# A change to a kernel

A Trainium2 kernel in raw Bass. Each change is traced through the code before it is run; then its result is given, and at the end why.

## The inputs

From the reference program:

~~~python
D_MODEL = 1024
BATCH = 1
SEQ = 256
DEPTH = 2
PLE_DIM = 256
HEAD_DIM = 64
SB_WIDTH = D_MODEL // 4
SB_HEADS = SB_WIDTH // HEAD_DIM
MLA_WIDTH = D_MODEL // 2
MLA_HEADS = MLA_WIDTH // HEAD_DIM
MLA_NOPE_DIM = 64
MLA_ROPE_DIM = 32
MLA_V_DIM = HEAD_DIM
MLA_Q_RANK = 384
MLA_KV_RANK = 256
CONV_WIDTH = D_MODEL // 4
CONV_K = 3
MIX_WIDTH = SB_WIDTH + MLA_WIDTH + CONV_WIDTH
IN_SIZES = (SB_WIDTH, SB_WIDTH, SB_WIDTH,
            MLA_Q_RANK, MLA_KV_RANK, MLA_ROPE_DIM,
            CONV_WIDTH, CONV_WIDTH, CONV_WIDTH)
IN_WIDTH = sum(IN_SIZES)
D_FF = 2816
Q_BLOCK = 128
ROPE_BASE = 10000.0
EPS = 1e-6
NEG_INF = -1e30
GRID_W = 64
CTX_LEN = 256
N_MIXERS = 4
ROPE_THETA = 10000.0
NORM_EPS = 1e-6
NEG_INF_2 = -1e30
DA_HEADS = D_MODEL // (2 * HEAD_DIM)
DA_V_DIM = 2 * HEAD_DIM
SWA_HEADS = D_MODEL // HEAD_DIM
SWA_KV_HEADS = 4
SWA_WINDOW = 128
GA_HEADS = D_MODEL // HEAD_DIM
GA_KV_HEADS = 4
NA_HEADS = D_MODEL // HEAD_DIM
NA_ROWS = 8
NA_COLS = 16
N_GROUPS = 4
def setup_inputs(seed=0):
    out = dict(first_inputs(seed))
    for name, value in second_inputs(seed + 1).items():
        if name != "x":
            out[name + "_2"] = value
    return out
def setup_inputs(seed=0):
    import zlib
    import numpy as np
    out = dict(_drawn_inputs(seed))
    spreads = {}
    factors = {'g_mla_q': 6.288,
     'g_mla_kv': 4.125,
     'g_ffn2_post': 2.867,
     'g_ple_pre': 3.799,
     'mod_b_2': 4.044,
     'norm1_g_2': 8.0,
     'norm2_g_2': 8.0,
     'a_lam_2': 5.555,
     'a_subln_g_2': 8.0,
     'b_sink_2': 8.0,
     'moe_router_g_b_2': 8.0,
     'moe_router_e_b_2': 8.0,
     'final_g_2': 2.887}
    for name, (base, spread) in spreads.items():
        noise = np.random.default_rng([zlib.crc32(name.encode()), seed]).standard_normal(out[name].shape)
        drawn = base * np.exp(spread * noise) if base else spread * noise
        out[name] = jnp.asarray(drawn.astype(out[name].dtype))
    for name, factor in factors.items():
        out[name] = (out[name] * factor).astype(out[name].dtype)
    return out
~~~

## The kernel

This version passes the check below. Parts that the changes do not touch are left out, as marked.

~~~python
from contextlib import ExitStack
import numpy as np
import concourse.bass as bass
from concourse import mybir
F32 = mybir.dt.float32
I32 = mybir.dt.int32
ALU = mybir.AluOpType
ACT = mybir.ActivationFunctionType
AX = mybir.AxisListType.X
ENG = mybir.EngineType
P = 128
D = 1024
KT = D // P
S = 256
# ... lines 15 to 32 left out
    def up(self, *what):
        self.count[1] += self.each
        self.table[(self.name,) + what] = self.count[1]
        return self.sem, self.each
    def at(self, *what):
        return self.sem, self.known[(self.name,) + what] if self.known else 1
# ... lines 39 to 41 left out
    def last(self):
        return self.sem, self.n
# ... lines 44 to 46 left out
    "pe_project": "pr_tile pr_rot kv_block", "pe_values": "v_tile", "pe_attend": "sc_done tw_turned av_done", "pe_out": "o_turned out_tile",
# ... lines 48 to 114 left out
    at, where = 0, {}
# ... lines 116 to 121 left out
class Kernel:
# ... lines 123 to 130 left out
        self.ps = stack.enter_context(nc.psum_tensor("ps", [P, 8, BANK], F32))
# ... lines 132 to 151 left out
    def first_memory(self):
# ... lines 153 to 207 left out
        tmp = [t[:, 0, 0:P] for t in (self.cvb, self.cvc, self.cvh)]
# ... lines 209 to 221 left out
        at = self.offset
# ... lines 223 to 251 left out
        self.h2 = self.take(KT, 2 * S)
        self.Q, self.K, self.V = (self.take(KT, 2 * S) for _ in range(3))
# ... lines 254 to 258 left out
        self.pr2 = self.take(2, 2 * BANK)
        self.at = self.take(2, 4 * P)
# ... lines 261 to 282 left out
        at = (i * DEPTH + l) * KT
        return self.cols[:, at:at + KT]
    def gain_mla(self, l):
        at = P
        return self.cols[:, at + l * 3:at + l * 3 + 3], self.cols[:, at + 6 + l * 2:at + 6 + l * 2 + 2]
    def conv_w(self, l, i, j):
        at = P + 10 + (l * 3 + i) * 2 + j
        return self.cols[:, at:at + 1]
    def mod_col(self, l, which, k, s):
        at = l * 48 + which * 8 + k
# ... lines 293 to 304 left out
    for i, (dst, parts) in enumerate(k.rows):
# ... lines 306 to 353 left out
    V, s = k.nc.vector, k.s
# ... lines 355 to 367 left out
    V, s = k.nc.vector, k.s
# ... lines 369 to 372 left out
    V, s = k.nc.vector, k.s
# ... lines 374 to 381 left out
    V, s = k.nc.vector, k.s
# ... lines 383 to 390 left out
    V, s, t, R = k.nc.vector, k.s, k.rope_t, slice(0, P)
# ... lines 392 to 439 left out
        last = pe.matmul(k.ps[:, 0, 0:S], k.c["ones"], k.sq[:, t, :], start=(t == 0), stop=(t == 7))
    last.then_inc(*s["post_summed"].up(l, name))
def dve_post_norm(k, l, name, y, gain):
    V, s, r = k.nc.vector, k.s, k.rscale[:, 0:S]
# ... lines 444 to 507 left out
    V, s, r = k.nc.vector, k.s, k.rscale[:, S:2 * S]
# ... lines 509 to 574 left out
def sp_latent_part(k, l, i):
# ... lines 576 to 579 left out
    w, n, at, width = ((uq, 3, 0, 64), (uq, 3, 64, 32), (ukv, 2, 0, 64), (ukv, 2, 64, 64))[i]
    dst = (k.uq, k.uq_turned, k.uk, k.uv)[i].rearrange("p t (h w) -> p t h w", h=8)
# ... lines 582 to 584 left out
def pe_ffn(k, l, f):
    pe, s, ps = k.nc.tensor, k.s, k.ps
# ... lines 587 to 611 left out
    def chunk(c):
# ... lines 613 to 669 left out
        free = {"P1": s["hid_done"].at(l, f, last_chunk, "11"), "P6": u.at(l, f, last_chunk, "u2"), "P7": u.at(l, f, last_chunk - 1, "12"), "P5": u.at(l, f, last_chunk - 1, "21"),
                "P3": u.at(l, f, last_chunk, "12"), "P4": u.at(l, f, last_chunk, "21")}
# ... lines 672 to 702 left out
        last = pe.matmul(k.ps[:, MOD_BANK, n:n + 1], k.sq[:, 0, n * P:(n + 1) * P], k.c["ones"][:, 0:1], start=True, stop=True, skip_group_check=True)
# ... lines 704 to 716 left out
def pe_modulate(k, l, m, slot, bank):
# ... lines 718 to 720 left out
    for t in (0, 2, 4, 6, 1, 3, 5, 7):
        g = t // 2
        last = pe.matmul(k.ps[32 * g:32 * g + 32, bank, :], k.cs[:, t, :], k.mslots[slot][:, t, :], start=(t % 2 == 0), stop=(t % 2 == 1),
                         tile_position=(0, 32 * g), skip_group_check=True)
# ... lines 725 to 729 left out
        last = pe.matmul(k.ps[:, bank, at + 2 * q:at + 2 * q + 2], row[:, q * P:(q + 1) * P], k.c["sel"], start=True, stop=True, skip_group_check=True)
    last.then_inc(*s["mod_turned"].up(l, m))
def dve_modulation_out(k, l, m, bank, at):
    V, s = k.nc.vector, k.s
    V.wait_ge(*s["mod_turned"].at(l, m))
    to = l * 48 + m * 4
# ... lines 736 to 738 left out
    act, s, ps = k.nc.scalar, k.s, k.ps
# ... lines 740 to 812 left out
    V, s = k.nc.vector, k.s
# ... lines 814 to 818 left out
    V, s = k.nc.vector, k.s
# ... lines 820 to 827 left out
    V, s = k.nc.vector, k.s
# ... lines 829 to 851 left out
    V, s = k.nc.vector, k.s
# ... lines 853 to 864 left out
    V, s, sq = k.nc.vector, k.s, k.sq
# ... lines 866 to 870 left out
def dve_ffn(k, l, f):
    V, s, ps = k.nc.vector, k.s, k.ps
# ... lines 873 to 887 left out
    def chunk(c):
# ... lines 889 to 944 left out
    last = CHUNKS - 1
# ... lines 946 to 966 left out
        V.tensor_scalar(k.diag[:, n, :], k.c["ident"], k.rpost[:, n:n + 1], None, ALU.mult).then_inc(*s["y_diag"].up(l, f, n))
# ... lines 968 to 976 left out
    half, n = HALF_OF[name], IN_AT[name][1]
# ... lines 978 to 985 left out
def sp_mixer(k, l):
# ... lines 987 to 990 left out
        at, n = IN_AT[name]
        sp.dma_start(mixer_weight(k, name), win[:, l * KT:(l + 1) * KT, at:at + n]).then_inc(*s[f"arrive{HALF_OF[name]}"].up("in", l, name))
    def load_out(i):
        half = (2, 3, 0, 1)[i]
# ... lines 995 to 1013 left out
    for d in (0, D // 2):
        sp.dma_start(rows[:, l * n:(l + 1) * n, d:d + D // 2], k.zeros.unsqueeze(1).broadcast_to([P, n, D // 2])).then_inc(*s["zeroed"].up(l, d))
# ... lines 1016 to 1025 left out
def pe_mixer(k, l):
    pe, s, c, ps, h = k.nc.tensor, k.s, k.c, k.ps, k.h
# ... lines 1028 to 1035 left out
    for t in range(KT):
        pe.wait_ge(*s["made"].at(l, "mix", t))
# ... lines 1038 to 1047 left out
        last = product("cq", j, k.banks(4, 2, S)[:, j, :], k.hu)
# ... lines 1049 to 1056 left out
        last = pe.matmul(ps[r, 7, 0:S], w[:, t, 256:288], h[:, t, :], start=(t % 2 == 0), stop=(t % 2 == 1), tile_position=(0, 32 * (t // 2)), skip_group_check=True)
# ... lines 1058 to 1060 left out
        last = pe.matmul(ps[:, 5, 0:S], c["ones"], k.sq[:, t, :], start=(t == 0), stop=(t == 2), skip_group_check=True)
# ... lines 1062 to 1067 left out
        last = pe.matmul(ps[:, 2 + hd % 2, (hd // 2) * P:(hd // 2 + 1) * P], k.sbk[r, hd // 2, P:S], k.sbq[r, hd // 2, P:S],
                         start=True, stop=True, skip_group_check=True)
# ... lines 1070 to 1072 left out
        last = pe.matmul(ps[:, 6, 0:S], c["ones"], k.sq[:, 3 + t, :], start=(t == 0), stop=(t == 1), skip_group_check=True)
# ... lines 1074 to 1105 left out
        last = pe.matmul(ps[ROPE, TURN_BANKS[2], i * S:(i + 1) * S], c[m], k.kr, start=True, stop=True, tile_position=(0, 64), skip_group_check=True)
# ... lines 1107 to 1147 left out
        at = 2 * (hd % 2) + hd // 2
        pe.matmul(ps[o, 3, (hd // 2) * S:(hd // 2 + 1) * S], k.sbv[:, 0, hd * 64:(hd + 1) * 64], az[:, at, 0:S], start=(hd // 2 == 0), stop=False, skip_group_check=True)
        last = pe.matmul(ps[o, 3, (hd // 2) * S + P:(hd // 2 + 1) * S], k.sbv[:, 1, hd * 64:(hd + 1) * 64], az[:, at, S:S + P],
                         start=False, stop=True, skip_group_check=True)
    last.then_inc(*on.up(l, "sb_out"))
    for g in range(6):
# ... lines 1154 to 1158 left out
        last.then_inc(*on.up(l, "turned", g))
    pe.wait_ge(*s["mx_act"].at(l, "cvh"))
    pe.wait_ge(*s["mx_act"].at(l, "ysb"))
    pe.wait_ge(*s["mx_act"].at(l, "turned", 5))
    pe.wait_ge(*s["mx_dve"].at(l, "turned", 4))
# ... lines 1164 to 1167 left out
        last = pe.matmul(ps[o, b, col + P:col + S], k.v[:, 1, hd * 64:(hd + 1) * 64], k.pt[:, hd, S:S + P], start=False, stop=True, skip_group_check=True)
# ... lines 1169 to 1181 left out
def act_mixer(k, l):
    act, s, ps = k.nc.scalar, k.s, k.ps
    up, on = s["mx_act"], s["mx_pe"]
# ... lines 1185 to 1211 left out
    for dst, banks, name in ((k.qh, Q_BANKS, "qh"), (k.kh, K_BANKS, "kh")):
        act.wait_ge(*on.at(l, name, 1))
        for i in range(2):
            last = act.activation(every_other(dst, 1, i), k.banks(banks[1], 1, S)[64 * i:64 * i + 64, :, :], ACT.Copy)
# ... lines 1216 to 1231 left out
    for g in (1, 3, 5):
        act.wait_ge(*on.at(l, "turned", g))
        act.activation(turned_home(k, g), k.banks(SCORE_BANKS[g], 1, S if g < 4 else P), ACT.Copy).then_inc(*up.up(l, "turned", g))
# ... lines 1235 to 1242 left out
def dve_mixer(k, l):
    V, s, c, ps = k.nc.vector, k.s, k.c, k.ps
    up, on = s["mx_dve"], s["mx_pe"]
    r2 = k.rscale[:, S:2 * S].unsqueeze(1).broadcast_to([P, 2, S])
# ... lines 1247 to 1253 left out
    V.tensor_tensor(k.cq, k.banks(4, 2, S)[:, 0:3, :], k.rscale[:, S:2 * S].unsqueeze(1).broadcast_to([P, 3, S]), ALU.mult).then_inc(*up.up(l, "cq"))
# ... lines 1255 to 1267 left out
    V.tensor_tensor(lg, lg, c["sb_neg"].unsqueeze(1).broadcast_to([P, 4, S + P]), ALU.mult).then_inc(*up.up(l, "lg"))
    V.wait_ge(*s["mx_product"].at(l, "c"))
    V.tensor_copy(k.cvc, k.banks(0, 1, S)).then_inc(*up.up(l, "cvc"))
    for dst, banks, name in ((k.qh, Q_BANKS, "qh"), (k.kh, K_BANKS, "kh")):
        V.wait_ge(*on.at(l, name, 0))
        for i in range(2):
            last = V.tensor_copy(every_other(dst, 0, i), k.banks(banks[0], 1, S)[64 * i:64 * i + 64, :, :])
        last.then_inc(*up.up(l, name, 0))
    R = ROPE
    s2, c2 = (t.unsqueeze(1).broadcast_to([P, 2, S]) for t in (k.sin, k.cos))
# ... lines 1278 to 1282 left out
    for i in range(4):
        r = slice(32 * i, 32 * i + 32)
        last = V.tensor_tensor(k.qh[R, :, :].rearrange("p (r i) s -> p r i s", r=2)[:, :, i, :], t1[r, :, :], t2[r, :, :], ALU.add)
# ... lines 1286 to 1291 left out
    V.tensor_tensor(k.kh[R, :, :], kr.unsqueeze(1).broadcast_to([32, 8, S]), t1.unsqueeze(1).broadcast_to([32, 8, S]), ALU.add).then_inc(*up.up(l, "k_rope"))
# ... lines 1293 to 1296 left out
    V.tensor_tensor(az, az, c["sb_add"].unsqueeze(1).broadcast_to([P, 4, S + P]), ALU.add).then_inc(*up.up(l, "sb_logits"))
    scale = float((64 + 32) ** -0.5)
    for g in range(7):
        if g < 6:
# ... lines 1301 to 1304 left out
            V.scalar_tensor_tensor(sc, src, scale, mask.unsqueeze(1).broadcast_to([P, n, w]), ALU.mult, ALU.add).then_inc(*up.up(l, "scaled", g))
# ... lines 1306 to 1309 left out
        if g > 0:
# ... lines 1311 to 1316 left out
            V.tensor_tensor(sc, sc, sm.unsqueeze(2).broadcast_to([P, n, w]), ALU.mult).then_inc(*up.up(l, "probs", g - 1))
    for g in (0, 2, 4):
        V.wait_ge(*on.at(l, "turned", g))
        V.tensor_copy(turned_home(k, g), k.banks(SCORE_BANKS[g], 1, S if g < 4 else P)).then_inc(*up.up(l, "turned", g))
# ... lines 1321 to 1372 left out
def sp_query_weights(k, i):
    sp, s = k.nc.sync, k.s
    sp.dma_start(k.qweights[i], columns(k.a["a_w_qkv_2"][0], 512 * i)).then_inc(*s[f"slot{i}"].up("chunk", i))
def pe_ple(k, l):
    pe, s, ps = k.nc.tensor, k.s, k.ps
# ... lines 1378 to 1386 left out
    for t in range(KT):
        pe.wait_ge(*s["made"].at(l, "ple", t))
# ... lines 1389 to 1396 left out
    for t in range(2):
        for i in range(2):
            last = pe.transpose(ps[:, 2, i * S + t * P:i * S + (t + 1) * P], k.pin[:, t, i * P:(i + 1) * P], k.c["ident"])
# ... lines 1400 to 1431 left out
def dve_ple(k, l):
    V, s = k.nc.vector, k.s
# ... lines 1434 to 1437 left out
    for b in range(2):
        V.wait_ge(*s["ple_product"].at(l, "gate", b))
        V.tensor_tensor(k.e[:, 2 * b:2 * b + 2, :], k.banks(b, 1, S), k.rscale[:, S:2 * S].unsqueeze(1).broadcast_to([P, 2, S]), ALU.mult).then_inc(*s["ple_scaled"].up(l, b))
# ... lines 1441 to 1470 left out
def act_context_shifts(k):
    act, s = k.nc.scalar, k.s
    for t in range(KT):
        H = k.h2[:, t, S:2 * S]
        act.wait_ge(*s["t_normed"].at("a0", t, 1))
        act.activation(H, H, ACT.Identity, bias=k.mod_col(0, 0, t, 1)).then_inc(*s["t_made"].up("a0", t, 1))
def pe_context_queries(k, tiles):
    pe, s = k.nc.tensor, k.s
    free = [s["ple_scaled"].at(1, 1), s["ple_gated"].at(1, 2), s["ple_gated"].at(1, 3), s["ple_done"].at(1, 0), s["ple_done"].at(1, 1), s["ple_done"].at(1, 2),
            s["c_out"].at(0), s["c_out"].at(1)]
    for j in tiles:
        if j % 4 == 0:
            pe.wait_ge(*s[f"slot{j // 4}"].at("chunk", j // 4))
        if j == 0:
            pe.wait_ge(*s["t_made"].at("a0", KT - 1, 1))
        pe.wait_ge(*free[j])
        for t in range(KT):
            last = pe.matmul(k.ps[:, CONTEXT_BANKS[j], 0:S], k.qweights[j // 4][:, t, j % 4 * P:(j % 4 + 1) * P], k.h2[:, t, S:2 * S],
# ... lines 1489 to 1497 left out
def sp_chunk(k, n, slot, src, *before):
# ... lines 1499 to 1502 left out
    dst = k.slots2[slot][:, 0:width].rearrange("p (a b) -> p a b", a=src.shape[1])
    sp.dma_start(dst, src).then_inc(*s[f"slot{slot}"].up("chunk", n))
def chunk_view(k, slot, width):
    return k.slots2[slot][:, 0:KT * width].rearrange("p (k f) -> p k f", k=KT)
def columns(w, at, n=512):
# ... lines 1508 to 1515 left out
def act_modulated(k, tag, which, l, streams):
# ... lines 1517 to 1521 left out
    for t in range(KT):
        for st in streams:
            H = k.h2[:, t, st * S:(st + 1) * S]
            act.wait_ge(*s["t_normed"].at(tag, t, st))
            act.activation(H, H, ACT.Identity, bias=k.mod_col(l, which, t, st)).then_inc(*s["t_made"].up(tag, t, st))
def dve_modulated(k, tag, which, l, streams):
    V, s = k.nc.vector, k.s
# ... lines 1529 to 1531 left out
        at = l * 48 + which * 8 + 8
# ... lines 1533 to 1538 left out
    for t in range(KT):
        for st in streams:
            c = slice(st * S, (st + 1) * S)
            V.scalar_tensor_tensor(k.h2[:, t, c], k.x[:, t, c], k.lnA[:, st, t:t + 1], r[:, c], ALU.mult, ALU.mult).then_inc(*s["t_normed"].up(tag, t, st))
def pe_project(k, tag, first, slots, ntok, tiles, dup=False, made=None, behind=None):
    pe, s = k.nc.tensor, k.s
    def rotate(j):
        pe.wait_ge(*s["pr_copied"].at(tag, j))
        if j >= 2:
            pe.wait_ge(*s["pr_sin"].at(tag, j - 2))
        elif behind:
            pe.wait_ge(*s["pr_sin"].at(behind, 6 + j))
        pe.matmul(k.ps[:, 4 + j % 2, 0:S], k.c["rotx"], k.pr2[:, j % 2, 0:S], start=True, stop=True, skip_group_check=True).then_inc(*s["pr_rot"].up(tag, j))
    n = tiles * 64 if dup else 512
    for j in range(tiles):
        w = chunk_view(k, slots[j // 4], n) if slots else k.qweights[j // 4]
        if slots and j % 4 == 0:
            pe.wait_ge(*s[f"slot{slots[j // 4]}"].at("chunk", first + j // 4))
        if not slots and j == 1:
            pe.wait_ge(*s["c_out"].at(7))
        if j >= 4:
            pe.wait_ge(*s["pr_out"].at(tag, j - 4))
        elif behind:
            pe.wait_ge(*s["pr_out"].at(behind, 4 + j))
        halves = ((0, 64), (64, 64)) if dup else ((0, P),)
        for o, m in halves:
            c0 = j * 64 if dup else (j % 4) * P
            for t in range(KT):
                if made is not None and j == 0:
                    pe.wait_ge(*made[t])
                last = pe.matmul(k.ps[o:o + m, j % 4, 0:ntok], w[:, t, c0:c0 + m], k.h2[:, t, 0:ntok], start=(t == 0), stop=(t == KT - 1),
                                 tile_position=(0, o), skip_group_check=True)
        last.then_inc(*s["pr_tile"].up(tag, j))
        if j > 0:
            rotate(j - 1)
    rotate(tiles - 1)
def act_project(k, tag, dst, ntok, tiles, behind=None):
    for j in range(tiles):
        act_project_tile(k, tag, dst, ntok, j, behind)
def factor_of(tag):
    return 0.125 if tag == "q0" else 1.0
def act_project_tile(k, tag, dst, ntok, j, behind=None):
    act, s = k.nc.scalar, k.s
    act.wait_ge(*s["pr_tile"].at(tag, j))
    if j >= 2:
        act.wait_ge(*s["pr_out"].at(tag, j - 2))
    elif behind:
        act.wait_ge(*s["pr_out"].at(behind, 6 + j))
    act.activation(k.pr2[:, j % 2, 0:S], k.ps[:, j % 4, 0:S], ACT.Copy).then_inc(*s["pr_copied"].up(tag, j))
    if ntok > S:
        act.activation(dst[:, j, S:2 * S], k.ps[:, j % 4, S:2 * S], ACT.Copy, scale=factor_of(tag)).then_inc(*s["pr_copied"].up(tag, j, "ctx"))
def dve_project(k, tag, dst, ntok, tiles):
    for j in range(tiles):
        dve_project_tile(k, tag, dst, ntok, j)
def dve_project_tile(k, tag, dst, ntok, j):
    V, s, f = k.nc.vector, k.s, factor_of(tag)
    tmp = k.pr2[:, j % 2, 0:S]
    V.wait_ge(*(s["pr_copied"].at(tag, j, "ctx") if ntok > S else s["pr_copied"].at(tag, j)))
    V.scalar_tensor_tensor(dst[:, j, 0:S], k.ps[:, j % 4, 0:S], f, k.c["cosx"], ALU.mult, ALU.mult).then_inc(*s["pr_cos"].up(tag, j))
    V.wait_ge(*s["pr_rot"].at(tag, j))
    V.scalar_tensor_tensor(tmp, k.ps[:, 4 + j % 2, 0:S], f, k.c["sinx"], ALU.mult, ALU.mult).then_inc(*s["pr_sin"].up(tag, j))
# ... lines 1600 to 1605 stand in the diff
    for c in range(0, cols, 512):
        m = min(512, cols - c)
        slot = slots[c // 512]
        w = chunk_view(k, slot, m)
        pe.wait_ge(*s[f"slot{slot}"].at("chunk", first + c // 512))
        for t in range(4):
            if n >= 2:
                pe.wait_ge(*s["v_out_act" if n % 2 else "v_out_dve"].at(tag, n - 2))
            for i in range(KT):
                last = pe.matmul(k.ps[:, 6 + n % 2, 0:m], k.h2[:, i, t * P:(t + 1) * P], w[:, i, :], start=(i == 0), stop=(i == KT - 1), skip_group_check=True)
            last.then_inc(*s["v_tile"].up(tag, n))
            n += 1
def act_values(k, tag, l, cols):
    act, s = k.nc.scalar, k.s
    for n in range(1, cols // min(512, cols) * 4, 2):
        m = min(512, cols)
        act.wait_ge(*s["v_tile"].at(tag, n))
        act.activation(k.vtok[l][:, n % 4, n // 4 * 512:n // 4 * 512 + m], k.ps[:, 6 + n % 2, 0:m], ACT.Copy).then_inc(*s["v_out_act"].up(tag, n))
def dve_values(k, tag, l, cols):
    V, s = k.nc.vector, k.s
    for n in range(0, cols // min(512, cols) * 4, 2):
        m = min(512, cols)
        V.wait_ge(*s["v_tile"].at(tag, n))
# ... lines 1629 to 1633 left out
def kv_part(k, v, m, half):
    at, n = (v * P, P) if v < 4 else ((v - 4) // 2 * S, S)
    return chunk_view(k, (2 if v < 4 else 4) + m, 512)[:, HK * half:HK * half + HK, at:at + n]
def kv_sums(k, v):
    return k.kvS[0 if v < 4 else 1]
def pe_keys_values(k):
    pe, s, ps, h = k.nc.tensor, k.s, k.ps, k.h2
# ... lines 1641 to 1650 left out
    def rotate(v):
        for j, made, bank in ((v, s["pr_copied"].at("k0", v), 4), (v + 4, u.at(v, "21"), 5)):
            pe.wait_ge(*made)
            pe.wait_ge(*(s["pr_sin"].at("k0", j - 1) if v else s["pr_sin"].at("q0", bank + 2)))
            pe.matmul(ps[:, bank, 0:S], k.c["rotx"], k.pr2[:, bank - 4, 0:S], start=True, stop=True, skip_group_check=True).then_inc(*s["pr_rot"].up("k0", j))
    for v in range(KV):
        if v % 4 == 0:
            for n in range(2):
                pe.wait_ge(*s[f"slot{2 + v // 2 + n}"].at("chunk", 2 + v // 2 + n))
        if v == 0:
            pe.wait_ge(*s["pr_out"].at("q0", 4))
# ... lines 1662 to 1665 left out
        if v == 0:
            pe.wait_ge(*s["pr_out"].at("q0", 6))
            pe.wait_ge(*s["kv_tokens"].at(4))
        else:
            pe.wait_ge(*(s["pr_cos"].at("k0", v - 1) if v < 5 else s["v_out_act"].at("v0", v - 5)))
        product(v, "P5")
        pe.wait_ge(*s["kv_sum"].at(v if v < 4 else v - v % 2, 3))
        pe.wait_ge(*(u.at(v - 1, "u2") if v else s["pr_out"].at("q0", 7)))
# ... lines 1674 to 1687 left out
def act_keys_values(k):
    act, s, ps = k.nc.scalar, k.s, k.ps
    for v in range(KV):
# ... lines 1691 to 1696 left out
        if v < 4:
            act.wait_ge(*(s["pr_out"].at("k0", v - 1) if v else s["pr_out"].at("q0", 6)))
            act.activation(k.pr2[:, 0, 0:S], ps[:, kv_bank(v, "P2"), 0:S], ACT.Copy).then_inc(*s["pr_copied"].up("k0", v))
# ... lines 1700 to 1702 left out
def dve_kv_tokens(k, i):
    V, s, up, h = k.nc.vector, k.s, k.s["kv_tokens"], k.h2
    T1, T2, T3, T4 = (k.kvT[:, n, :, :] for n in range(4))
    if i == 1:
        V.wait_ge(*s["t_made"].at("a0", KT - 1, 1))
        V.wait_ge(*s["t_made"].at("a0", HK - 1, 0))
    if i == 4:
        V.wait_ge(*s["t_made"].at("a0", KT - 1, 0))
# ... lines 1711 to 1715 left out
def dve_kv_sum(k, v, i):
    V, w = k.nc.vector, k.s["kv_sum"]
# ... lines 1718 to 1722 left out
    if i == 1:
        for n in range(2):
            slot = (2 if v < 4 else 4) + n
            V.wait_ge(*k.s[f"slot{slot}"].at("chunk", slot))
# ... lines 1727 to 1734 left out
def dve_keys_values(k):
    V, s, ps = k.nc.vector, k.s, k.ps
    block, u, snap = s["kv_block"], s["kv_u"], s["kv_snap"]
    p1, p5, p7 = k.kv_snaps
    def cos(j, src):
        V.tensor_tensor(k.K[:, j, 0:S], src, k.c["cosx"], ALU.mult).then_inc(*s["pr_cos"].up("k0", j))
    def turned(v):
        for j, bank in ((v, 4), (v + 4, 5)):
            tmp = k.pr2[:, bank - 4, 0:S]
            V.wait_ge(*s["pr_rot"].at("k0", j))
            V.tensor_tensor(tmp, ps[:, bank, 0:S], k.c["sinx"], ALU.mult).then_inc(*s["pr_sin"].up("k0", j))
            V.wait_ge(*s["pr_sin"].last())
            V.tensor_tensor(k.K[:, j, 0:S], k.K[:, j, 0:S], tmp, ALU.add).then_inc(*s["pr_out"].up("k0", j))
    for v in range(KV):
        ahead = {0: 1, 1: 2, 2: 3, 3: 4, 5: 6}.get(v)
        at = (v - 4) // 2 * S
        if v < 4:
            to12, to21, to22 = k.K[:, v, S:2 * S], k.pr2[:, 1, 0:S], k.K[:, v + 4, S:2 * S]
# ... lines 1753 to 1771 left out
        if 1 <= v <= 4:
            turned(v - 1)
        if v < 4:
            V.wait_ge(*s["pr_copied"].at("k0", v))
# ... lines 1776 to 1781 left out
        if 1 <= v < 4:
            V.wait_ge(*s["pr_out"].at("k0", v + 3))
        V.tensor_tensor(to21, k.kvu2, ps[:, kv_bank(v, "P4"), 0:S], ALU.add).then_inc(*u.up(v, "21"))
        if v < 4:
            V.wait_ge(*u.last())
            cos(v + 4, k.pr2[:, 1, 0:S])
# ... lines 1788 to 1797 left out
def pe_attend(k, l, items):
    pe, s, ps = k.nc.tensor, k.s, k.ps
    N, maps, behind = len(items), 2 if l else 1, 3 if l else 4
    for n in range(N + behind):
        if n < N:
# ... lines 1803 to 1805 left out
            for m in range(2):
                r = slice(64 * m, 64 * m + 64)
                last = pe.matmul(ps[:, 2 * (n % 2) + m, 0:nk], k.Q[r, q, t * P:(t + 1) * P], k.K[r, kt, k0:k0 + nk], start=True, stop=(l == 0), skip_group_check=True)
            if l:
                for m in range(2):
                    last = pe.matmul(ps[:, 2 * (n % 2) + m, 0:S], k.c["ident"], k.c[f"swa{t}"][:, 0:S], start=False, stop=True, skip_group_check=True)
            last.then_inc(*s["sc_done"].up(l, n))
        i = n - behind
        if i >= 0:
# ... lines 1815 to 1825 left out
            else:
                for j in range(4):
                    for m in range(2):
                        last = pe.matmul(ps[64 * m:64 * m + 64, b, 0:P], k.vtok[1][:, j, kt * 64:(kt + 1) * 64], k.at[:, m, j * P:(j + 1) * P],
                                         start=(j == 0), stop=(j == 3), tile_position=(0, 64 * m), skip_group_check=True)
            last.then_inc(*s["av_done"].up(l, i))
        i = n - 2
        if 0 <= i < N:
            nk = items[i][4]
            pr = probs(k, i, nk)
            for m in range(maps):
# ... lines 1837 to 1841 left out
                for j in range(nk // P):
                    last = pe.transpose(ps[:, b, j * P:(j + 1) * P], pr[:, m, j * P:(j + 1) * P], k.c["ident"])
                last.then_inc(*s["tw_turned"].up(l, i, m))
def dve_attend_a(k, items):
    V, s, ps = k.nc.vector, k.s, k.ps
    N = len(items)
# ... lines 1848 to 1877 left out
def act_attend_a(k, items):
    act, s, ps = k.nc.scalar, k.s, k.ps
    N = len(items)
# ... lines 1881 to 1905 left out
    V, s, ps = k.nc.vector, k.s, k.ps
# ... lines 1907 to 1934 left out
def act_attend_b(k, items):
    act, s, ps = k.nc.scalar, k.s, k.ps
    N, l = len(items), 1
    for n in range(N + 3):
# ... lines 1939 to 1958 left out
        if i >= 0:
            q, t = items[i][0], items[i][1]
            act.wait_ge(*s["av_done"].at(l, i))
            act.activation(k.h2[:, q, t * P:(t + 1) * P], ps[:, 6 + i % 2, 0:P], ACT.Copy).then_inc(*s["av_out_act"].up(l, i))
# ... lines 1963 to 1972 left out
def dve_attention_a_end(k):
    V, s = k.nc.vector, k.s
# ... lines 1975 to 1978 left out
    for n in range(8):
        t, h0 = n // 2, 4 * (n % 2)
        o = rows_of(k)[:, t, h0 * P:(h0 + 4) * P].rearrange("p (h d) -> p h d", h=4)
        V.tensor_tensor(o, o, ss[:, t, h0:h0 + 4].unsqueeze(2).broadcast_to([P, 4, P]), ALU.mult).then_inc(*s["o_scaled"].up(n))
# ... lines 1983 to 2004 left out
        self.before = self.small(nt, 32)
        self.nb, self.nbb, self.base, self.ibase = self.small(1), self.small(P), self.small(33), self.small(33).bitcast(I32)
# ... lines 2007 to 2026 left out
class Picked(Routing):
    def __init__(self, k, l):
        self.numbers(l)
        V, K = k.Vflat, k.Kflat
        self.V, self.at, self.end = V, 0, 4096
# ... lines 2032 to 2054 left out
        V = k.Vflat
        self.V, self.at, self.end = V, 1024, 4096
# ... lines 2057 to 2072 left out
        at = k.at.rearrange("p a b -> p (a b)")
# ... lines 2074 to 2088 left out
def router_load(k, queue, m):
# ... lines 2090 to 2092 left out
    queue.dma_start(m.bias[:, 0:4], a["moe_router_g_b_2"][l:l + 1, :].broadcast_to([P, 4])).then_inc(*s.up())
    queue.dma_start(m.bias[:, 4:36], a["moe_router_e_b_2"][l:l + 1, :].broadcast_to([P, 32])).then_inc(*s.up(l))
def sp_expert_part(k, l, e, i):
# ... lines 2096 to 2099 left out
    if i < 2:
        src = w.rearrange("l e (p k) f -> p (l e) (k f)", p=P)[:, e + l * NE, :]
        dst = k.wslots[slot]
    else:
        q = P // BLOCK[l]
        src = w.rearrange("l e (q p j) d -> p (l e q) (j d)", q=q, p=P)[:, (e + l * NE) * q:(e + l * NE + 1) * q, :]
        dst = k.wslots[slot].rearrange("p (q d) -> p q d", q=q)
    sp.dma_start(dst, src).then_inc(*s[f"slot{slot}"].up("expert", l, e))
def sp_experts_rows(k, m, first):
    sp, s, l = k.nc.sync, k.s, m.l
    for p in range(3 * NE):
        if p == 10:
            sp_wait_first_gated(k, m)
        elif p != 11:
            sp.wait_ge(*(first[ROW_SLOTS[p]] if p < 10 else s["moe_ended"].at(l, "expert", (p - 10) // 3)))
        sp_expert_part(k, l, p // 3, p % 3)
# ... lines 2116 to 2133 left out
    pe, s, ps, c, l, nt = k.nc.tensor, k.s, k.ps, k.c, m.l, m.nt
# ... lines 2135 to 2143 left out
def dve_first_of(k, m, vals, n, mx, eq, oh):
    V, r, nt = k.nc.vector, k.s["r_dve"], m.nt
# ... lines 2146 to 2148 left out
    V.tensor_tensor(eq, vals, mx.unsqueeze(2).broadcast_to([P, nt, n]), ALU.is_ge).then_inc(*r.up())
    V.wait_ge(*r.last())
    V.tensor_tensor(eq, eq, k.c["desc"][:, 8 - n:8].unsqueeze(1).broadcast_to([P, nt, n]), ALU.mult).then_inc(*r.up())
# ... lines 2152 to 2154 left out
    V.tensor_tensor(oh, eq, m.tmp1.unsqueeze(2).broadcast_to([P, nt, n]), ALU.is_equal).then_inc(*r.up())
def dve_choice(k, m):
    V, s, ps, c, l, nt, BL = k.nc.vector, k.s, k.ps, k.c, m.l, m.nt, m.BL
# ... lines 2158 to 2162 left out
    V.tensor_tensor(m.ge, lg[:, :, 0:4], m.mg.unsqueeze(2).broadcast_to([P, nt, 4]), ALU.subtract).then_inc(*r.up(l, "group"))
# ... lines 2164 to 2170 left out
    V.tensor_tensor(O1, ogb, o1.unsqueeze(2).broadcast_to([P, nt, 4, 8]), ALU.mult).then_inc(*r.up())
    dve_first_of(k, m, leg, 8, m.m2, eq, o2)
    V.wait_ge(*r.last())
    V.tensor_tensor(O2, ogb, o2.unsqueeze(2).broadcast_to([P, nt, 4, 8]), ALU.mult).then_inc(*r.up())
# ... lines 2175 to 2190 left out
    V.tensor_scalar(m.base, ps[:, b_base, 0:33], float(BL), None, ALU.mult).then_inc(*r.up())
    V.tensor_copy(m.ibase, ps[:, b_base, 0:33]).then_inc(*r.up(l, "based"))
    V.wait_ge(*r.last())
    V.tensor_tensor(m.pos, ps[:, b_ranks, 0:nt * 32].rearrange("p (t e) -> p t e", t=nt), m.base[:, 0:32].unsqueeze(1).broadcast_to([P, nt, 32]), ALU.add).then_inc(*r.up())
# ... lines 2195 to 2201 left out
    V, s, l = k.nc.vector, k.s, m.l
# ... lines 2203 to 2215 left out
    nc, last = k.nc, MAXROWS // m.BL
# ... lines 2217 to 2221 left out
    pe, s, ps = k.nc.tensor, k.s, k.ps
# ... lines 2223 to 2246 left out
    pe, s, ps = k.nc.tensor, k.s, k.ps
# ... lines 2248 to 2250 left out
        for half in range(2):
# ... lines 2252 to 2291 left out
def pe_shift_half(k, m, t, half):
    R = slice(32 * t, 32 * t + 32)
    k.nc.tensor.matmul(k.ps[:, HALF_BANKS[t, half], :], m.rootT[R, :], m.shift_rows[R, t // 2, 512 * half:512 * half + 512], start=False, stop=True,
                       tile_position=(32 * t, 0), skip_group_check=True).then_inc(*k.s["xs_shifted"].up(t, half))
# ... lines 2296 to 2392 left out
def dve_places(k, m, g, wait=True):
    V = k.nc.vector
    V.wait_ge(*m.step("picks", g, 0, 3))
    V.tensor_tensor(m.pick_parts.rearrange("p i t c -> p (i t) c"), m.c["iota"][:, 0:32].unsqueeze(1).broadcast_to([P, 8, 32]),
                    m.at_pick.rearrange("p i t -> p (i t)").unsqueeze(2).broadcast_to([P, 8, 32]), ALU.is_equal).then_inc(m.n["picks"].sem, 1)
# ... lines 2398 to 2402 left out
def pe_pick_rows(k, m):
    for t in range(4):
        for q in range(4):
            last = k.nc.tensor.matmul(k.ps[32 * q:32 * q + 32, 1, 0:256], m.pick[:, t, :], m.rows[:, t, 256 * q:256 * q + 256], start=(t == 0), stop=(t == 3),
                                      tile_position=(0, 32 * q), skip_group_check=True)
    last.then_inc(m.n["x_picked"].sem, 1)
def pe_experts_picked(k, m):
# ... lines 2410 to 2416 left out
    for e in range(NE):
# ... lines 2418 to 2422 left out
        with pe.Fori(first_block(k, m, e, ENG.PE), first_block(k, m, e + 1, ENG.PE)) as g:
            pe.wait_ge(*m.step("x_ready", g, 1, 1))
            pe.wait_ge(*m.step("hidden", g, 0, 1))
            for wv, a in ((wg, 0), (wu, F)):
                for t in range(KT):
                    for q in range(4):
                        last = pe.matmul(ps[BL * q:BL * q + BL, 0, a:a + F], m.xeT[:, t, :], wv[:, t, F * q:F * q + F], start=(t == 0), stop=(t == KT - 1),
                                         tile_position=(0, BL * q), skip_group_check=True)
# ... lines 2431 to 2435 left out
            pe.transpose(ps[:, 2, 0:P], m.hb, k.c["ident"]).then_inc(m.n["h_turned"].sem, 1)
# ... lines 2437 to 2441 left out
            for f in range(4):
                for q in range(4):
                    last = pe.matmul(ps[BL * q:BL * q + BL, 3, 0:W], m.hT[:, f, :], wd[:, f, W * q:W * q + W], start=(f == 0), stop=(f == 3),
                                     tile_position=(0, BL * q), skip_group_check=True)
            last.then_inc(m.n["down"].sem, 1)
        pe.matmul(ps[0:32, 0, 511:512], k.c["ident"][:, 0:32], k.c["ident"][:, 0:1], start=True, stop=True, skip_group_check=True).then_inc(*s["moe_ended"].up(l, "expert", e))
# ... lines 2448 to 2495 left out
def pool_store(k, m, b, which):
    BL, W = m.BL, m.W
# ... lines 2498 to 2538 left out
def act_square_part(k, m, t, g):
    act, s, l = k.nc.scalar, k.s, m.l
    act.wait_ge(*s["moe_added"].at(l, t, g))
    act.activation(k.sqb[:, (2 * t + g) % 4, :].rearrange("p (j c) -> p j c", j=4), k.x[:, 4 * g:4 * g + 4, t * P:(t + 1) * P], ACT.Square).then_inc(*s["t_squared"].up("a1", t, g))
def pe_sum_part(k, t, g, bank):
    pe, s = k.nc.tensor, k.s
    pe.wait_ge(*s["t_squared"].at("a1", t, g))
    for j in range(4):
        last = pe.matmul(k.ps[:, bank, 0:P], k.c["ones"], k.sqb[:, (2 * t + g) % 4, j * P:(j + 1) * P], start=(g == 0 and j == 0), stop=(g == 1 and j == 3), skip_group_check=True)
    last.then_inc(*s["t_summed"].up("a1", t, g))
def act_root_part(k, t, bank):
    act, s = k.nc.scalar, k.s
    act.wait_ge(*s["t_summed"].at("a1", t, 1))
    act.activation(k.at[:, 0, t * P:(t + 1) * P], k.ps[:, bank, 0:P], ACT.Sqrt, scale=1.0 / D, bias=k.eps[:, 0:1]).then_inc(*s["t_root"].up("a1", t))
def dve_factor_part(k, t):
    V, s = k.nc.vector, k.s
    r = k.at[:, 0, t * P:(t + 1) * P]
    V.wait_ge(*s["t_root"].at("a1", t))
    V.reciprocal(r, r).then_inc(*s["t_recip"].up("a1", t))
def act_shift_stream(k, t, st):
    act, s = k.nc.scalar, k.s
    H = k.h2[:, t, st * S:(st + 1) * S]
    act.wait_ge(*s["t_normed"].at("a1", t, st))
    act.activation(H, H, ACT.Identity, bias=k.mod_col(1, 0, t, st)).then_inc(*s["t_made"].up("a1", t, st))
def dve_norm_stream(k, t, st):
    V, s = k.nc.vector, k.s
    c = slice(st * S, (st + 1) * S)
    V.scalar_tensor_tensor(k.h2[:, t, c], k.x[:, t, c], k.lnA[:, st, t:t + 1], k.at[:, 0, c], ALU.mult, ALU.mult).then_inc(*s["t_normed"].up("a1", t, st))
def pe_queries_between(k, m):
# ... lines 2568 to 2574 left out
    for j in range(KT):
        w = chunk_view(k, (2, 3)[j // 4], 512)
        if j % 4 == 0:
            pe.wait_ge(*s[f"slot{(2, 3)[j // 4]}"].at("chunk", 8 + j // 4))
        if j >= 4:
            pe.wait_ge(*s["pr_out"].at("q1", j - 4))
        for t in range(KT):
            if j == 0:
                pe.wait_ge(*s["t_made"].at("a1", t, 0))
            last = pe.matmul(k.ps[:, j % 4, 0:S], w[:, t, (j % 4) * P:(j % 4 + 1) * P], k.h2[:, t, 0:S], start=(t == 0), stop=(t == KT - 1), skip_group_check=True)
        last.then_inc(*s["pr_tile"].up("q1", j))
# ... lines 2586 to 2600 left out
def pe_rotate_queries(k, j):
    pe, s = k.nc.tensor, k.s
    pe.wait_ge(*s["pr_copied"].at("q1", j))
    if j >= 2:
        pe.wait_ge(*s["pr_sin"].at("q1", j - 2))
    pe.matmul(k.ps[:, 4 + j % 2, 0:S], k.c["rotx"], k.pr2[:, j % 2, 0:S], start=True, stop=True, skip_group_check=True).then_inc(*s["pr_rot"].up("q1", j))
def act_queries_between(k, m):
# ... lines 2608 to 2621 left out
    for j in range(KT):
        act_project_tile(k, "q1", k.Q, S, j)
# ... lines 2624 to 2636 left out
def dve_queries_between(k, m):
# ... lines 2638 to 2654 left out
    for j in range(KT):
        dve_project_tile(k, "q1", k.Q, S, j)
# ... lines 2657 to 2669 left out
def pe_project_rows(k, m, first, slots, src):
    pe, s, ps = k.nc.tensor, k.s, k.ps
    for j in range(KT):
        slot = slots[j // 4]
        w = chunk_view(k, slot, 512)
        if j % 4 == 0:
            pe.wait_ge(*s[f"slot{slot}"].at("chunk", first + j // 4))
# ... lines 2677 to 2693 left out
def pe_turn_rows(k, i):
    pe, s = k.nc.tensor, k.s
    pe.wait_ge(*s["out_added"].at(1, i))
    for t in range(2):
        last = pe.transpose(k.ps[:, 4 + 2 * t + i // 4, (i % 4) * P:(i % 4 + 1) * P], k.x[:, i, t * P:(t + 1) * P], k.c["ident"])
    last.then_inc(*s["xr_turned"].up(i))
def pe_row_factors(k, m):
# ... lines 2701 to 2705 left out
    for q in range(4):
        last = pe.matmul(ps[32 * q:32 * q + 32, 3, 128:384], k.c["ones"][:, 0:32], m.gates[:, 2 * q:2 * q + 2, :], start=True, stop=True,
                         tile_position=(0, 32 * q), skip_group_check=True)
# ... lines 2709 to 2719 left out
def pe_residual_rows(k):
    pe, s = k.nc.tensor, k.s
    for half in range(2):
        for t in range(2):
            pe.wait_ge(*s["xr_out"].at(t, half))
            pe.matmul(acc_bank(k, t, half), k.c["ident"], token_rows(k, t, 2 * half, 2), start=True, stop=False, skip_group_check=True)
# ... lines 2726 to 2749 left out
def dve_row_factors(k, m):
# ... lines 2751 to 2756 left out
    V.tensor_tensor(m.wsh, m.wr, shift.unsqueeze(2).broadcast_to([P, KT, 36]), ALU.mult).then_inc(*r.up())
    V.tensor_tensor(m.stairs[:, 1, :].rearrange("p (a b) -> p a b", a=8), c["stair"].rearrange("p (a b) -> p a b", a=8),
                    shift.unsqueeze(2).broadcast_to([P, 8, 16]), ALU.mult).then_inc(*r.up())
    V.wait_ge(*r.last())
    V.tensor_reduce(m.wsum, m.wsh.rearrange("p k e -> p e k"), AX, ALU.add).then_inc(*r.up())
    V.tensor_tensor(m.wp, m.wr, m.gain.unsqueeze(2).broadcast_to([P, KT, 36]), ALU.mult).then_inc(*r.up())
    V.tensor_tensor(m.stairs[:, 0, :].rearrange("p (a b) -> p a b", a=8), c["stair"].rearrange("p (a b) -> p a b", a=8),
                    m.gain.unsqueeze(2).broadcast_to([P, 8, 16]), ALU.mult).then_inc(*r.up())
    V.memset(m.zero, 0.0).then_inc(*r.up())
    V.tensor_tensor(m.gates, k.c["ident"].unsqueeze(1).broadcast_to([P, KT, P]), gate.unsqueeze(2).broadcast_to([P, KT, P]), ALU.mult).then_inc(*r.up("factors"))
# ... lines 2767 to 2773 left out
def act_router_rows(k, m):
    act, s, l = k.nc.scalar, k.s, m.l
    act.wait_ge(*s["r_logits"].at(l))
    act.dma_start(final_gain(k), k.a["final_g_2"].rearrange("(o u c) -> o u c", o=1, u=4).broadcast_to([P, 4, 256])).then_inc(*s["gain_in"].up())
# ... lines 2778 to 2800 left out
def pe_pick(k, m, bank=1):
    for t in range(2):
        for q in range(4):
            rows = token_rows(k, t, 0, 4).rearrange("p u (r v c) -> p v c u r", v=4, c=2)[:, q, :, :, :]
            last = k.nc.tensor.matmul(k.ps[32 * q:32 * q + 32, bank, 0:256], m.pick[:, t, :], rows, start=(t == 0), stop=(t == 1),
                                      tile_position=(0, 32 * q), skip_group_check=True)
    last.then_inc(m.n["x_picked"].sem, 1)
def pe_turn_picked(k, m):
    for c in range(2):
        last = k.nc.tensor.transpose(k.ps[:, 1, 256 + c * P:256 + (c + 1) * P], m.xe[:, c * P:(c + 1) * P], k.c["ident"])
    last.then_inc(m.n["x_turned"].sem, 1)
def pe_put(k, m, second, stop=False):
    for q in range(4):
        R, t = slice(32 * q, 32 * q + 32), (q + second) % 2
        last = k.nc.tensor.matmul(acc_bank(k, t, q // 2)[:, q % 2, :], m.putT[R, t, :], m.yb[R, :], start=False, stop=stop,
                                  tile_position=(32 * q, 0), skip_group_check=True)
    return last
def pe_experts_rows(k, m):
# ... lines 2819 to 2824 left out
    for e in range(NE):
# ... lines 2826 to 2830 left out
        with pe.Fori(first_block(k, m, e, ENG.PE), first_block(k, m, e + 1, ENG.PE)) as g:
            pe.wait_ge(*m.step("x_ready", g, 2, 2))
            pe.wait_ge(*m.step("hidden", g, 0, 1))
            for wv, a in ((wg, 0), (wu, F)):
                for t in range(KT):
                    for q in range(4):
                        last = pe.matmul(ps[BL * q:BL * q + BL, 0, a:a + F], m.xeT[:, t, :], wv[:, t, F * q:F * q + F], start=(t == 0), stop=(t == KT - 1),
                                         tile_position=(0, BL * q), skip_group_check=True)
# ... lines 2839 to 2847 left out
            for t in range(2):
                last = pe.transpose(ps[:, 3, 256 + t * P:256 + (t + 1) * P], m.put[:, t, :], k.c["ident"])
# ... lines 2850 to 2854 left out
            pe.transpose(ps[:, 2, 0:P], m.hb, k.c["ident"]).then_inc(m.n["h_turned"].sem, 1)
# ... lines 2856 to 2858 left out
            for f in range(4):
                for q in range(4):
                    last = pe.matmul(ps[BL * q:BL * q + BL, 3, 0:W], m.hT[:, f, :], wd[:, f, W * q:W * q + W], start=(f == 0), stop=(f == 3),
                                     tile_position=(0, BL * q), skip_group_check=True)
            last.then_inc(m.n["down"].sem, 1)
        pe.matmul(ps[0:32, 0, 511:512], k.c["ident"][:, 0:32], k.c["ident"][:, 0:1], start=True, stop=True, skip_group_check=True).then_inc(*s["moe_ended"].up(l, "expert", e))
# ... lines 2865 to 2908 left out
def dve_turned(k, m, g):
    V = k.nc.vector
    gain, shift = (m.cols[:, i, :].rearrange("p (h j) -> p j h", j=2).unsqueeze(3).broadcast_to([P, 2, 4, 32]) for i in range(2))
# ... lines 2912 to 2971 left out
def sp_program(k, ms, out):
# ... lines 2973 to 2988 left out
    sp_experts(k, ms[0], {2: s["kv_block"].at(3, "P2"), 3: s["kv_block"].at(3, "P4"), 4: s["kv_block"].at(KV - 1, "P2"), 5: s["kv_block"].at(KV - 1, "P4"),
                          0: s["out_tile"].at(0, 3), 1: s["out_tile"].at(0, 7), 6: s["xs_shifted"].at(*HALVES[-1]), 7: s["xs_shifted"].at(*HALVES[-1]), 9: s["out_tile"].at(0, 7)})
    w = a["b_w_qkv_2"][0]
    sp_chunk(k, 8, 2, columns(w, 0), s["moe_ended"].at(0, "expert", 30))
    sp_chunk(k, 9, 3, columns(w, 512))
    sp_chunk(k, 10, 4, columns(w, D, S))
    sp_chunk(k, 11, 5, columns(w, D + S, S), s["gathered1"].at(0, 1))
    w = a["b_w_o_2"][0]
    sp_chunk(k, 12, 0, columns(w, 0), s["moe_turned"].at(0, 3, 1))
    sp_chunk(k, 13, 1, columns(w, 512))
    sp.dma_start(k.sink, a["b_sink_2"].broadcast_to([P, 16])).then_inc(*s["sink_in"].up())
# ... lines 3000 to 3006 stand in the diff
    pe, s = k.nc.tensor, k.s
    pe_setup(k)
    for l in range(DEPTH):
        pe_ffn(k, l, 0)
        pe_mixer(k, l)
        pe_ffn(k, l, 1)
        pe_ple(k, l)
    pe_context_queries(k, (2, 3, 4, 5))
    for t in range(KT):
        pe_sums(k, "a0", t)
    pe_context_queries(k, (6, 7))
    pe.wait_ge(*s["const2"].at())
    pe_project(k, "q0", 0, None, S, 8, made=[s["t_made"].at("a0", t, 0) for t in range(KT)])
    pe_keys_values(k)
    pe.wait_ge(*s["kv_u"].at(KV - 1, "21"))
    pe.wait_ge(*s["v_out_act"].at("v0", KV - 5))
    pe_attend(k, 0, items_a())
    pe_attention_a_end(k)
    pe.wait_ge(*s["o_out"].at(7))
    pe_project_picked(k, ms[0], 6, (0, 1), k.Q)
# ... lines 3027 to 3035 stand in the diff
    pe.wait_ge(*s["av_out_act"].at(1, 15))
    pe_project_rows(k, ms[1], 12, (0, 1), k.h2)
    pe_residual_rows(k)
    pe_count(k, ms[1])
    pe_experts_rows(k, ms[1])
def act_program(k, ms):
    act, s = k.nc.scalar, k.s
    act_setup(k)
    ready = first_x(k)
    for l in range(DEPTH):
        act_ffn(k, l, 0, k.gain(0, l), ready)
# ... lines 3047 to 3055 left out
    act_context_queries(k, (2, 3, 4, 5))
    act_modulated(k, "a0", 0, 0, (0,))
    act_context_queries(k, (6, 7))
    act_project(k, "q0", k.Q, S, 8)
    act_keys_values(k)
    act_attend_a(k, items_a())
    act_attention_a_end(k)
    router_load(k, act, ms[0])
    act.dma_start(*ms[0].const3).then_inc(*s["const30"].up(0))
    act_project_picked(k, ms[0])
# ... lines 3066 to 3072 stand in the diff
    act_router_rows(k, ms[1])
    act_experts_rows(k, ms[1])
    act_final(k)
def dve_program(k, ms):
    V, s = k.nc.vector, k.s
    dve_setup(k)
    for l in range(DEPTH):
        dve_ffn(k, l, 0)
        dve_mixer(k, l)
        dve_ffn(k, l, 1)
        dve_ple(k, l)
    V.wait_ge(*s["added"].last())
    dve_modulated(k, "a0", 0, 0, (0,))
    V.wait_ge(*s["const2"].at())
    dve_first_queries(k)
    dve_keys_values(k)
    dve_attend_a(k, items_a())
    dve_attention_a_end(k)
    dve_project_picked(k, ms[0])
# ... lines 3092 to 3098 stand in the diff
    dve_project_rows(k, ms[1])
    dve_router_rows(k, ms[1])
    dve_experts_rows(k, ms[1])
    dve_final(k, ms[1])
def pool_program(k, ms):
    pool, s = k.nc.gpsimd, k.s
    pool_setup(k)
    for l in range(DEPTH):
        pool_prepare(k, l, "mix", added_before(k, l, "ffn0"))
        pool_mixer(k, l)
        if l == 1:
# ... lines 3110 to 3140 left out
~~~

## The check

Each version is built for the chip and then run in the instruction-level simulator with its race detector on. The run must end, and the outputs must be finite and agree with the reference within bounds. A version can fail by a data race, a semaphore race, a deadlock, NaN or inf, wrong values, a read of memory that it has not written, or a refusal by the build. The simulator fills memory that was never written with NaN and refuses most reads of bytes that still belong to an earlier tile.

## Change 1, to the kernel above

~~~diff
--- before.py
+++ after.py
@@ -1600,6 +1600,49 @@
     V.wait_ge(*s["pr_cos"].last())
     V.wait_ge(*s["pr_sin"].last())
     V.tensor_tensor(dst[:, j, 0:S], dst[:, j, 0:S], tmp, ALU.add).then_inc(*s["pr_out"].up(tag, j))
+def pe_keys_twice(k):
+    pe, s, ps = k.nc.tensor, k.s, k.ps
+    w = chunk_view(k, 4, S)
+    pe.wait_ge(*s["slot4"].at("chunk", 10))
+    for b in range(2):
+        pe.wait_ge(*s["pr_out"].at("q1", 4 + b))
+        for t in range(KT):
+            if b == 0:
+                pe.wait_ge(*s["t_made"].at("a1", t, 1))
+            last = pe.matmul(ps[:, b, :], w[:, t, b * P:(b + 1) * P], k.h2[:, t, :], start=(t == 0), stop=(t == KT - 1), skip_group_check=True)
+        last.then_inc(*s["pr_tile"].up("k1", b))
+    for j in range(4):
+        base, half = k.pr2[:, j // 2, 0:2 * S], slice(j % 2 * 64, j % 2 * 64 + 64)
+        twice, turned = (k.c[n][:, half].unsqueeze(1).broadcast_to([P, 2, 64]) for n in ("ident", "rotx"))
+        pe.wait_ge(*s["pr_copied"].at("k1", j // 2))
+        if j < 2:
+            pe.wait_ge(*s["pr_out"].at("q1", 6 + j))
+        else:
+            pe.wait_ge(*s["pr_out"].at("k1", j - 2))
+            pe.wait_ge(*s["pr_copied"].at("k1", j - 2, "ctx"))
+        pe.matmul(ps[:, 2 + j % 2, :], twice, base, start=True, stop=True, skip_group_check=True)
+        pe.matmul(ps[:, 4 + j % 2, 0:S], turned, base[:, 0:S], start=True, stop=True, skip_group_check=True).then_inc(*s["pr_rot"].up("k1", j))
+def act_keys_twice(k):
+    act, s, ps = k.nc.scalar, k.s, k.ps
+    for b in range(2):
+        act.wait_ge(*s["pr_tile"].at("k1", b))
+        act.wait_ge(*s["pr_out"].at("q1", 6 + b))
+        act.activation(k.pr2[:, b, 0:2 * S], ps[:, b, :], ACT.Copy).then_inc(*s["pr_copied"].up("k1", b))
+    for j in range(4):
+        act.wait_ge(*s["pr_rot"].at("k1", j))
+        act.activation(k.K[:, j, S:2 * S], ps[:, 2 + j % 2, S:2 * S], ACT.Copy).then_inc(*s["pr_copied"].up("k1", j, "ctx"))
+def dve_keys_twice(k):
+    V, s, ps = k.nc.vector, k.s, k.ps
+    for j in range(4):
+        dst, tmp = k.K[:, j, 0:S], k.pr2[:, j % 2, 2 * S:3 * S]
+        V.wait_ge(*s["pr_rot"].at("k1", j))
+        if j >= 2:
+            V.wait_ge(*s["pr_out"].at("k1", j - 2))
+        V.tensor_tensor(dst, ps[:, 2 + j % 2, 0:S], k.c["cosx"], ALU.mult).then_inc(*s["pr_cos"].up("k1", j))
+        V.tensor_tensor(tmp, ps[:, 4 + j % 2, 0:S], k.c["sinx"], ALU.mult).then_inc(*s["pr_sin"].up("k1", j))
+        V.wait_ge(*s["pr_cos"].last())
+        V.wait_ge(*s["pr_sin"].last())
+        V.tensor_tensor(dst, dst, tmp, ALU.add).then_inc(*s["pr_out"].up("k1", j))
 def pe_values(k, tag, first, slots, cols):
     pe, s = k.nc.tensor, k.s
     n = 0
@@ -3000,7 +3043,7 @@
     router_load(k, sp, ms[1])
     sp.dma_start(*ms[1].const3).then_inc(*s["const31"].up(1))
     done, probs_read = s["sc_done"].at(1, 15), s["tw_turned"].at(1, 15, 1)
-    sp_experts_rows(k, ms[1], {2: s["pr_tile"].at("q1", 3), 3: s["pr_tile"].at("q1", 7), 4: s["pr_tile"].at("k1", 3), 5: s["v_tile"].at("v1", 3),
+    sp_experts_rows(k, ms[1], {2: s["pr_tile"].at("q1", 3), 3: s["pr_tile"].at("q1", 7), 4: s["pr_tile"].at("k1", 1), 5: s["v_tile"].at("v1", 3),
                                7: done, 9: done, 6: probs_read, 0: s["out_tile"].at(1, 3), 1: s["out_tile"].at(1, 7), 8: s["out_tile"].at(1, 7)})
     sp_final(k, out)
 def pe_program(k, ms):
@@ -3027,9 +3070,10 @@
     pe_count(k, ms[0])
     pe_experts_picked(k, ms[0])
     pe_queries_between(k, ms[0])
-    pe_project(k, "k1", 10, (4,), 2 * S, 4, dup=True, made=[s["t_made"].at("a1", t, 1) for t in range(KT)], behind="q1")
+    pe_keys_twice(k)
     pe_values(k, "v1", 11, (5,), S)
     pe.wait_ge(*s["pr_out"].at("k1", 3))
+    pe.wait_ge(*s["pr_copied"].at("k1", 3, "ctx"))
     pe.wait_ge(*s["v_out_dve"].at("v1", 2))
     pe.wait_ge(*s["v_out_act"].at("v1", 3))
     pe_attend(k, 1, items_b())
@@ -3066,7 +3110,7 @@
     act_router_picked(k, ms[0])
     act_experts_picked(k, ms[0])
     act_queries_between(k, ms[0])
-    act_project(k, "k1", k.K, 2 * S, 4, behind="q1")
+    act_keys_twice(k)
     act_values(k, "v1", 1, S)
     act_attend_b(k, items_b())
     act_project_rows(k, ms[1])
@@ -3092,7 +3136,7 @@
     dve_router_picked(k, ms[0])
     dve_experts_picked(k, ms[0])
     dve_queries_between(k, ms[0])
-    dve_project(k, "k1", k.K, 2 * S, 4)
+    dve_keys_twice(k)
     dve_values(k, "v1", 1, S)
     V.wait_ge(*s["sink_in"].at())
     dve_attend_b(k, items_b())
~~~

### Trace

1. The diff, hunk by hunk.
- New `pe_keys_twice`: reads slot 4 and `k.h2`. It writes banks 0 and 1 (full, 512 columns), banks 2 and 3 (full), and banks 4 and 5 (0:256). It raises `pr_tile` twice and `pr_rot` four times.
- New `act_keys_twice`: copies banks 0 and 1 into `k.pr2[:, b, 0:512]`, then bank `2 + j % 2` columns 256:512 into `k.K[:, j, 256:512]`. It raises `pr_copied` six times.
- New `dve_keys_twice`: reads bank `2 + j % 2` columns 0:256 and bank `4 + j % 2`. It writes `k.K[:, j, 0:256]` and `k.pr2[:, j % 2, 512:768]`.
- `sp_program`: the release of slot 4 moves from `pr_tile` ("k1", 3) to ("k1", 1).
- `pe_program`: swaps the call and adds a wait on `pr_copied` ("k1", 3, "ctx") before `pe_attend`.
- `act_program` and `dve_program`: swap the calls.

2. Values. `w` is `chunk_view(k, 4, S)`, so 8 x 256 columns. For b = 0 the product is heads 0 and 1 (64 rows each) over 512 tokens; for b = 1 it is heads 2 and 3. For j = 0, `half` is 0:64, and `ident[:, 0:64]` repeated twice yields rows 0:64 of base 0 in both halves of the output. For j = 3, base 1 and columns 64:128 give head 3 twice. The old `dup` form used `c0 = j * 64` and wrote head j at rows 0 and 64, so the duplication agrees. `rotx[:, half]` repeated gives the rotated head twice, provided that `rotx` is made of two equal 64-wide blocks. The constant's construction is left out, so this rests on its use on paired heads in "q1".

3. Operand forms. The stationary operand is `[P, 2, 64]` with a step of 0 in the middle and 128 columns in all. Its partitions come from dim 0, as required. The moving side is `[P, 512]` and the output is one full bank of fp32. Whether the builder takes a three-dimensional stationary view is not printed for another call, and the Trainium skill does not say that a zero step is forbidden. A small uncertainty remains here.

4. Bounds of `pr2`. `self.pr2 = self.take(2, 2 * BANK)` with a 512-column bank gives 1024 columns per half. The base uses 0:512 and the temporary uses 512:768, so they are disjoint and inside the buffer.

5. Are banks 0 and 1 free? "q1" tiles 4 and 5 used them last. The waits `s["pr_out"].at("q1", 4 + b)` come after the vector engine's cosine read, which itself follows the scalar copy. Both readers are finished. The hidden stream work still leaves `t_made` ("a1", t, 1) awaited for every t at b = 0, and `t_made` ("a1", t, 0) was awaited on the same queue in `pe_queries_between`. The `h2` input is complete.

6. Is `pr2` free for the base copy? For b = 0, ACT waits for `pr_tile` ("k1", 0) and `pr_out` ("q1", 6). The latter follows the last read of `pr2[:, 0, 0:256]` as a temporary, and the rotation of query tile 6 was read before its `pr_sin`. For b = 1 the same holds with tile 7. Closed by `act.wait_ge(*s["pr_out"].at("q1", 6 + b))`.

7. PE reuse of banks 2 to 5. At j = 0 it waits `pr_copied` ("k1", 0) and `pr_out` ("q1", 6), which retires query tile 6 in bank 2 and its rotation in bank 4. At j = 1, tile 7 does this for banks 3 and 5. At j = 2 it waits `pr_out` ("k1", 0) for the vector reads of banks 2 and 4, and `pr_copied` ("k1", 0, "ctx") for the scalar read of bank 2. At j = 3 it waits for both with index 1. PE reuse is closed on both readers. The duplicating matmul carries no increment, but the skill's TensorE page says that matmuls complete in program order, so `pr_rot` from the following matmul covers it.

8. What separates the two readers of the duplicated bank? At j = 0, ACT executes `act.wait_ge(*s["pr_rot"].at("k1", j))` and reads `ps[:, 2, 256:512]`. DVE executes `V.wait_ge(*s["pr_rot"].at("k1", j))` and reads `ps[:, 2, 0:256]`. Both are released by the same increment. DVE has no wait on `pr_copied`, and ACT has no wait on `pr_cos`.
The columns are disjoint, but they lie in one 2 KiB bank across all four quadrants. The Trainium skill's PSUM page states that ScalarE and VectorE accesses to one bank and quadrant at the same time collide, read against read and at disjoint columns included.

9. Does a later index order them? At j = 1 the pair is bank 3, again released together by `pr_rot` ("k1", 1). At j = 2, DVE's extra wait is `pr_out` ("k1", 0), its own increment, and ACT has none. PE's waits at j = 2 retire the j = 0 readers before rewriting bank 2, then release both again. At j = 3 bank 3 repeats this. All four trips leave the pair open.
The removed path had the missing edge: `dve_project_tile` waits `s["pr_copied"].at(tag, j, "ctx") if ntok > S`, so with 512 tokens the vector read started only after the scalar read of the same bank ended. That wait went with the replaced call.

10. Vector-side hazards. `V.wait_ge(*s["pr_cos"].last())` and the matching `pr_sin` wait precede the add. At j = 2 the temporary is rewritten only after `pr_out` ("k1", 0). Closed.

11. Slot 4. Its only readers are now the 16 base matmuls, and `pr_tile` ("k1", 1) follows the last one, so the expert load cannot overtake them. No wait names `pr_tile` ("k1", 3) in the printed lines.

12. Entry into attention. PE waits `pr_out` ("k1", 3) and the new `pr_copied` ("k1", 3, "ctx"), covering both halves of `k.K`, and the base copies come earlier on ACT's counter. Banks 0 to 5 are drained. No cycle appears: base product, copy, duplication and the two reads run forward only.

13. Weighing. Arithmetic, buffer reuse and semaphore counts hold on the printed lines. The three-dimensional stationary operand is a minor build risk. The certain defect is the unordered ACT and DVE read of bank 2 at j = 0, released by one event and repeated on every trip. The forecast is a PSUM bank conflict reported as a data race.

Verdict before the run: it fails with a data race (chance of passing: 7 in 100).

### Result

The version was refused by the build.

~~~text
AssertionError: matmul: the stationary operand (lhsT) lowers to [[53200, 128], [0, 2], [1, 64]], which must be a [K, M] pattern with exactly one free dimension (got 3 dims including the partition dim); slice or rearrange lhsT so its free dims merge (the compiler back end: "RHS AP can only have one free dimension")
  line 3180, in built: return nc, arrays, program(nc, totals, aps, out)
  line 3163, in program: pe_program(k, ms)
  line 3073, in pe_program: pe_keys_twice(k)
  line 1623, in pe_keys_twice: pe.matmul(ps[:, 2 + j % 2, :], twice, base, start=True, stop=True, skip_group_check=True)
~~~

## Trying a fix

The message refuses the stationary operand at the first duplicating matmul, `twice, base`. Step 3 left this form open. `k.c["ident"][:, half]` has 64 columns; `unsqueeze(1).broadcast_to([P, 2, 64])` gives [53200, 128] for the partitions, [0, 2] for the repeat and [1, 64] for the columns. A zero step cannot merge with a unit step, so two free dimensions remain where one is allowed. The change's `twice, turned` line set this off, and `turned` carries the same slip. A repair must supply plain 64-column operands and still fill 128 output partitions: one matmul per output half, at column tiles 0 and 64, as `pe_project` did with `dup`, needs no new constant. The refusal also hid the bank 2 and 3 readers of steps 8 and 9; the dropped wait on "ctx" returns.

~~~diff
--- before.py
+++ after.py
@@ -1614,5 +1614,5 @@
     for j in range(4):
         base, half = k.pr2[:, j // 2, 0:2 * S], slice(j % 2 * 64, j % 2 * 64 + 64)
-        twice, turned = (k.c[n][:, half].unsqueeze(1).broadcast_to([P, 2, 64]) for n in ("ident", "rotx"))
+        twice, turned = (k.c[n][:, half] for n in ("ident", "rotx"))
         pe.wait_ge(*s["pr_copied"].at("k1", j // 2))
         if j < 2:
@@ -1621,6 +1621,9 @@
             pe.wait_ge(*s["pr_out"].at("k1", j - 2))
             pe.wait_ge(*s["pr_copied"].at("k1", j - 2, "ctx"))
-        pe.matmul(ps[:, 2 + j % 2, :], twice, base, start=True, stop=True, skip_group_check=True)
-        pe.matmul(ps[:, 4 + j % 2, 0:S], turned, base[:, 0:S], start=True, stop=True, skip_group_check=True).then_inc(*s["pr_rot"].up("k1", j))
+        for o in (0, 64):
+            pe.matmul(ps[o:o + 64, 2 + j % 2, :], twice, base, start=True, stop=True, tile_position=(0, o), skip_group_check=True)
+        for o in (0, 64):
+            last = pe.matmul(ps[o:o + 64, 4 + j % 2, 0:S], turned, base[:, 0:S], start=True, stop=True, tile_position=(0, o), skip_group_check=True)
+        last.then_inc(*s["pr_rot"].up("k1", j))
 def act_keys_twice(k):
     act, s, ps = k.nc.scalar, k.s, k.ps
@@ -1637,4 +1640,5 @@
         dst, tmp = k.K[:, j, 0:S], k.pr2[:, j % 2, 2 * S:3 * S]
         V.wait_ge(*s["pr_rot"].at("k1", j))
+        V.wait_ge(*s["pr_copied"].at("k1", j, "ctx"))
         if j >= 2:
             V.wait_ge(*s["pr_out"].at("k1", j - 2))
~~~

Each stationary operand now has one free dimension of 64 columns, and the two column tiles fill both halves of the bank. `pr_rot` still rises once per j, on the last of four matmuls. The added vector wait follows a scalar copy that needs only `pr_rot`, so it closes no cycle. What remains open is the left-out construction of `rotx` and earlier users of `pr2` columns 256:768, likely finished by then. Chance of passing: 83 in 100.

The patched version passed the check.

The run confirms that plain 64-column operands are accepted at both column tiles and that no later fault shows in the check; the patched version was not run on a chip. Plain 64-column operands are not the only repair, although the try says "must": a stored constant that holds the two copies side by side in 128 columns also has one free dimension. The patch cures the fault for the check. The added "ctx" wait was not tested alone; it gives up the overlap of ACT's and DVE's reads of a bank. Finished users of `pr2` and the form of `rotx` remained guesses at left-out lines.

## Why change 1 failed

The rule comes from the build: a plain matmul's stationary operand (no DoubleRow `perf_mode`, as here) is `[K, M]` with exactly one free dimension. Two free dims with counts above 1 merge only if the outer step equals the inner count times the inner step, here 64; a repeat has step 0. Before the change, `pe_project` with `dup=True` took the plain slice `w[:, t, c0:c0 + m]` and repeated the product over `halves` instead of repeating columns in the operand.

On a chip. The build refuses this version, so no program exists and nothing reaches a chip.

The trace in hindsight. Step 3 met the place and left it as "A small uncertainty remains here", and step 13 called it "a minor build risk". Step 3 wrote out the shape `[P, 2, 64]` but never tried to merge the free dims. It looked for a rule against a zero step, while the rule concerns the number of free dims.

The removed path gave a hint: `pe_project` duplicated through `halves = ((0, 64), (64, 64))` with `tile_position=(0, o)`. The multi-dimensional view in `pe_pick` is the moving operand.

Step 13 also ranked a run-time conflict above a refusal that comes before any run. The ACT and DVE reads of one bank in steps 8 and 9 are a real gap by the PSUM page, and the missing order is certain from the code, but no run shows it, and the data race forecast from it was not reported. The patched version closes that gap: DVE's wait on `pr_copied` ("k1", j, "ctx") puts its read after ACT's read of that bank.

To carry over. When a change passes a broadcast or rearranged view as a matmul's stationary operand, write out its [step, count] pairs and check that the free dims merge into one; a zero-step repeat before a unit-step run does not. Settle such operand questions before ranking run-time races.
